# A change to a kernel

A Trainium2 kernel in raw Bass. Each change is traced through the code before it is run; then its result is given, and at the end why.

## The inputs

From the reference program:

~~~python
D_MODEL = 1024
BATCH = 1
SEQ = 256
DEPTH = 2
N_EVEN = (DEPTH + 1) // 2
N_ODD = DEPTH // 2
HEAD_DIM = 64
ATT_HEADS = D_MODEL // (2 * HEAD_DIM)
ATT_WIDTH = ATT_HEADS * HEAD_DIM
ROPE_DIM = HEAD_DIM // 4
ROPE_THETA = 500000.0
DILATED_BRANCHES = ((128, 1), (512, 4), (2048, 16))
ATT_BLOCK = 128
NEG_INF = -1e30
SSM_WIDTH = D_MODEL - ATT_WIDTH
SSM_GROUP = 16
SSM_GROUPS = SSM_WIDTH // SSM_GROUP
SSM_STATE = 64
EVEN_IN = 3 * ATT_WIDTH + SSM_WIDTH
LRU_WIDTH = D_MODEL
LRU_BLOCKS = 4
LRU_BLOCK_DIM = LRU_WIDTH // LRU_BLOCKS
CONV_WIDTH = 4
RG_C = 8.0
FFN_HIDDEN = -(-8 * D_MODEL // (3 * 256)) * 256
NORM_EPS = 1e-6
GRID_W = 64
ROPE_THETA_2 = 10000.0
Q_BLOCK = 128
EPS = 1e-6
N_MIXERS = 2
N_MEM = 256
MEM_HEADS = 4
MEM_HEAD_DIM = 128
MEM_W = MEM_HEADS * MEM_HEAD_DIM
MLA_HEADS = 8
MLA_Q_RANK = 384
MLA_KV_RANK = 256
MLA_NOPE = 128
MLA_ROPE = 64
MLA_V = 128
MLA_IN_W = MLA_Q_RANK + MLA_KV_RANK + MLA_ROPE
GQA_HEADS = 8
GQA_KV_HEADS = 2
GQA_HEAD_DIM = 128
def setup_inputs(seed=0):
    out = dict(first_inputs(seed))
    for name, value in second_inputs(seed + 1).items():
        if name != "x":
            out[name + "_2"] = value
    return out
def setup_inputs(seed=0):
    import zlib
    import numpy as np
    out = dict(_drawn_inputs(seed))
    spreads = {}
    factors = {'s5_a_re': 8.0,
     'rg_conv_b': 2.902,
     'rg_b_r': 8.0,
     'rg_b_i': 8.0,
     'mem_norm_2': 8.0,
     'norm_mix_2': 6.133,
     'memq_norm_2': 8.0,
     'memk_norm_2': 8.0,
     'mla_q_a_norm_2': 8.0,
     'mla_kv_a_norm_2': 8.0,
     'mla_q_norm_2': 8.0,
     'mla_k_norm_2': 8.0,
     'gqa_q_norm_2': 8.0,
     'gqa_k_norm_2': 8.0}
    for name, (base, spread) in spreads.items():
        noise = np.random.default_rng([zlib.crc32(name.encode()), seed]).standard_normal(out[name].shape)
        drawn = base * np.exp(spread * noise) if base else spread * noise
        out[name] = __import__('jax').numpy.asarray(drawn.astype(out[name].dtype))
    for name, factor in factors.items():
        out[name] = (out[name] * factor).astype(out[name].dtype)
    return out
~~~

## The kernel

This version passes the check below. Parts that the changes do not touch are left out, as marked.

~~~python
import numpy as np
import concourse.bass as bass
from concourse import mybir
from collections import namedtuple
from contextlib import ExitStack
F = 2816
CH = 2048
NR = 3
NW = 3
FAST = (2, 4, 6, 8)
NF = len(FAST)
SETS = (3, 6, 9)
NS = 2 * len(SETS)
BANKS = ((0, 1), (6, 7), (4, 5), (0, 2), (1, 3), (6, 7), (2, 4), (3, 5), (0, 1), (6, 4), (7, 5))
# ... lines 15 to 23 left out
def ffn_chunks(gate, up, uo, down, lead):
# ... lines 25 to 36 left out
    for ci in range(11):
        k = 2 * ci
        if ci in FAST:
# ... lines 40 to 94 left out
def pack(inputs, order):
    out = np.zeros((len(order), 128, CH), np.float32)
    for n, pieces in enumerate(order):
        at = 0
# ... lines 99 to 158 left out
    cs, sn = [], []
# ... lines 160 to 178 left out
def numbered(names):
    return {n: i + 1 for i, n in enumerate(names.split())}
# ... lines 181 to 192 left out
SIGNALS = """w0 w1 w2 hi lo used
    c_c c_id c_x0 c_x1 c_p c_i c_t c_B c_C c_m c_S c_bc c_tb c_gr c_mem c_o0 c_o1
    warm fills half fin turn hthi htlo x yg sq var rs hi2 rowsq hsq
    th an fold yhi ylo
# ... lines 197 to 199 left out
    sa sf sfh sr tr thi tlo tu ms eo cb gr gs gsh gsl qa qt qc cu c7 cv j1 j2 n1h n1l neg added0 added1
# ... lines 201 to 213 left out
def program(nc, A, PLAN, NCH):
# ... lines 215 to 223 left out
    with top:
        S = Signals(*[top.enter_context(nc.semaphore("s_" + n)) for n in SIGNALS.split()])
# ... lines 226 to 252 left out
        RAW = sb("RAW", [128, NR, CH])
# ... lines 254 to 369 left out
        def ydst(f, k):
            return (YAh, YAl, k) if k < 12 else (FB[f][0], FB[f][1], k - 12)
# ... lines 372 to 379 left out
        def fold_n(f, g):
            return 11 * f + g + 1
        FAST_AT = [2 * a + j for a in SETS for j in (0, 1)] + [22 + ci for ci in FAST]
        FASTS = {PLAN[FFNS[f]][i]: len(FAST_AT) * f + n for f in range(4) for n, i in enumerate(FAST_AT)}
# ... lines 384 to 394 left out
        def set_n(f, a):
            return len(SETS) * f + SETS.index(a)
# ... lines 397 to 401 left out
        def rests_ready(e, c):
            if c in ADDS:
                e.wait_ge((S.added0, S.added1)[ADDS.index(c)], 16)
# ... lines 405 to 420 left out
        def pe(e):
# ... lines 422 to 532 left out
            def rows_mm(cs, per, nkt, N, src, banks, before=None, hook=None, off=0, keep=None, at=None):
                k = 0
                for ci, c in enumerate(cs):
# ... lines 536 to 551 left out
            def fast_chunk(f, ci, c):
                i, m = FAST.index(ci), FASTS[c]
                hi, lo, j = ydst(f, 2 * ci)
# ... lines 555 to 561 left out
                def half_sum():
                    e.wait_ge(S.tlo, 4 * m + 2)
                    if i == 0:
                        e.wait_ge(S.ylo, fold_n(f, 10))
# ... lines 566 to 584 left out
            def set_mm(f, a, cs, folds):
                n, m0 = set_n(f, a), 4 * FASTS[cs[0]]
                C11, C21 = BANKS[a]
# ... lines 588 to 597 left out
                    return GSh[:, i, w], GSl[:, i, w]
                def add(b, x, w, start=False, stop=False):
                    return mm3(PS[:, b, :], *x, *w, start, stop, not (start or stop))
                def T(i, j, ready):
                    e.wait_ge(S.tlo, m0 + ready)
                    return set_t(f, a, i, j)
                def rows(c, k, t, half, b):
                    o = (k % 2) * 1024 + half * 512
                    return product(c, PS[:, b, :], (HTh, HTl), k, t, slice(o, o + 512), False, k == 7, True)
                def bank_free(b):
                    for g in in_bank(a, b):
                        e.wait_ge(S.ylo, fold_n(f, g))
                rests_ready(e, cs[0])
                bank_free(C11)
                add(C11, Y(0, 0, 0), W(0, 1), start=True)
                rests_ready(e, cs[1])
                add(C11, Y(1, 0, 0), W(1, 1), stop=True).then_inc(S.qa, 1)
                e.wait_ge(S.gsl, 2 * f + 2)
                bank_free(C12)
                add(C12, sum_of(0, 2), T(0, 0, 1), start=True).then_inc(S.qt, 1)
                add(C12, sum_of(1, 2), T(1, 0, 3), stop=True).then_inc(S.qt, 1)
                e.wait_ge(S.cu, n + 1)
                add(C22, sum_of(0, 1), T(0, 1, 2)).then_inc(S.qt, 1)
# ... lines 621 to 633 stand in the diff
                add(C21, Y(0, 1, 1), T(0, 1, 7))
                add(C21, Y(1, 1, 1), T(1, 1, 8))
                e.wait_ge(S.j2, n + 1)
                rests_ready(e, cs[2])
                for t, b in enumerate((C12, C22)):
                    for k in (4, 5):
                        tk = rows(cs[2], k, t, 1, b)
                tk.then_inc(S.used, 1)
                folds()
                rests_ready(e, cs[3])
                for t in range(2):
                    for k in (6, 7):
                        for half in range(2):
                            tk = rows(cs[3], k, t, half, BANKS[a + half][t])
                tk.then_inc(S.used, 1)
            def wide_mm(cs, ed, src_of, before, behind=None, at=0, f=None):
                n, fast = len(cs), f is not None
                def both(c, k, t):
                    hi, lo, j = src_of(k)
                    for half in range(2):
                        o = (k % 2) * 1024 + half * 512
                        tk = product(c, PS[:, 2 * t + half, :], (hi, lo), j, t, slice(o, o + 512), k == 0,
                                     k == 2 * n - 1 or fast and t == 1 and half == 1 and k == 2 * FAST[-1] - 1, fast and k > 2 * FAST[-1])
                    return tk
                for ci, c in enumerate(cs[:-2]):
                    if c in FASTS:
                        before(ci)
                        fast_chunk(f, ci, c)
                        continue
                    rests_ready(e, c)
                    before(ci)
                    for t in range(2):
                        for k in (2 * ci, 2 * ci + 1):
                            tk = both(c, k, t)
                    tk.then_inc(S.used, 1)
                    if ci == at and behind:
                        behind()
                for t in range(2 if ed < 8 else 1):
                    for i in range(4):
                        c = cs[n - 2 + i // 2]
                        if t == 0 and i % 2 == 0:
                            rests_ready(e, c)
                            before(n - 2 + i // 2)
                        if f is not None and i == 0:
                            e.wait_ge(S.cb, 8 * f + 4 * t + 4)
                        if t == 1 and i == 3 and ed < 8:
                            turn(ed, 0)
                        tk = both(c, 2 * n - 4 + i, t)
                        if t == 0 and i == 3:
                            tk.then_inc(S.half, 1)
                        if t == 1 and i % 2:
                            tk.then_inc(S.used, 1)
                if ed == 8:
                    e.wait_ge(S.cb, 8 * f + 8)
                    last_rows(cs, src_of)
# ... lines 689 to 700 left out
            def ffn(f, ed):
                cs = PLAN[FFNS[f]]
                AN = FB[f][4]
                def fold(g):
                    b = FOLD_BANK[g]
                    for h in in_bank(g, b):
                        e.wait_ge(S.ylo, fold_n(f, h))
                    for t in range(2):
                        e.wait_ge(S.an, gt_n(f, g, t))
                        for j in range(2):
                            o = j * 256 + t * 128
                            tk = transp(PS[:, b, o:o + 128], AN[:, g % 2, t, 128 * j:128 * j + 128])
                    tk.then_inc(S.fold, 1)
                def free(g, b):
                    for h in in_bank(g, b):
                        e.wait_ge(S.ylo, fold_n(f, h))
                    for h, t in [(h, BANKS[h].index(b)) for h in range(g) if b in BANKS[h]][-1:]:
                        e.wait_ge(S.an, gt_n(f, h, t))
                def group(g, folds=None):
                    for n, c in enumerate(cs[2 * g:2 * g + 2]):
                        if n and folds:
                            folds()
                        rests_ready(e, c)
                        for t, b in enumerate(BANKS[g]):
                            if n == 0:
                                free(g, b)
                            for k in range(4 * n, 4 * n + 4):
                                w = slice(512 * (k % 4), 512 * (k % 4) + 512)
                                tk = product(c, PS[:, b, :], (HTh, HTl), k, t, w, k == 0, k == 7)
                        tk.then_inc(S.used, 1)
                def two_folds(g):
                    fold(g)
                    fold(g + 1)
                edge_mm(cs[0:2], 4, 512, BANKS[0], ed)
                group(1)
                group(2, lambda: two_folds(0))
                set_mm(f, 3, cs[6:10], lambda: fold(2))
                group(5, lambda: two_folds(3))
                set_mm(f, 6, cs[12:16], lambda: fold(5))
# ... lines 740 to 746 stand in the diff
                    for q in range(4):
                        tk = transp(PS[:, 6 + ri, 128 * q:128 * q + 128], AB[:, ri, 4 * q:4 * q + 4, :].rearrange("p j c -> p (j c)"))
                tk.then_inc(S.bet, 1)
            def direct_terms():
                e.wait_ge(S.pd, PD["CF"])
                e.wait_ge(S.bbe, 2)
                for q in range(4):
                    for ri in range(2):
                        for j in range(4):
                            tk = e.matmul(PS[32 * j:32 * j + 32, 6, 32 * q:32 * q + 32], BS[:, ri, 4 * q + j, :], CFo[:, ri, 4 * q + j, :],
                                          start=q == 0 and ri == 0, stop=q == 3 and ri == 1)
                tk.then_inc(S.k0p, 1)
            def b_u(q):
                if q:
                    e.wait_ge(S.bread, q)
                for half in range(2):
                    if half:
                        e.wait_ge(S.bhalf, q + 1)
                    for par, B in enumerate((BBe, BB)):
                        for ri in range(2):
                            for j in (2 * half, 2 * half + 1):
                                rows, o = slice(32 * j, 32 * j + 32), 256 * half + 128 * ri
                                tk = e.matmul(PS[:, 4 + j % 2, o:o + 128], B[rows, ri, q, :], uT[rows, q, par:256:2],
                                              start=half == 0 and par == 0 and ri == 0, stop=half == 1 and par == 1 and ri == 1)
                    tk.then_inc(S.bu if half else S.bhalf, 1)
            def c_h(q):
# ... lines 773 to 777 left out
                for j in range(4):
                    rows = slice(32 * j, 32 * j + 32)
                    e.matmul(PS[rows, b, 0:128], K0[rows, q, :], uT[rows, q, 0:256:2], start=True, stop=False)
                if q == 0:
                    e.wait_ge(S.pp, PP["CF"])
                for n, i in enumerate((0, 3, 1, 2)):
# ... lines 784 to 856 left out
            def attention_ahead(base, heads, P, PT, Y, ready, fill, pvfree, tfree=None):
                def products(h):
# ... lines 859 to 862 left out
                    for t in range(2):
                        for i, (q, k) in enumerate(parts):
# ... lines 865 to 972 left out
            wide_mm(PLAN["ev_out"], 1, lambda k: (YAh, YAl, EV_OUT[k // 2] + k % 2), ev_ready, ev_behind)
# ... lines 974 to 994 left out
            def first(fn):
# ... lines 996 to 1018 left out
            rows_mm(PLAN["mem01"], 4, 8, 512, MT, (2, 3), first(lambda t: e.wait_ge(S.tg, 3 + t)))
            rows_mm(PLAN["od2"], 4, 8, 512, HT, (0, 1), first(lambda t: e.wait_ge(S.kz, 1 + t)),
                    at={1: [lambda: gain_turn(KZ, "memk0", (4, 5), lambda jp: e.wait_ge(S.tg, 5 + jp))]})
            rows_mm(PLAN["od3"], 4, 8, 512, HT, (6, 7), first(lambda t: e.wait_ge(S.tg, 7 + t)), at={1: [lambda: od_turn(2)]})
            wide_mm(PLAN["od_out"], 3, lambda k: (YAh, YAl, k), out_ready, lambda: od_turn(3))
            ffn(1, 3)
            def c_turn(ks, b):
                for i, k in enumerate(ks):
# ... lines 1027 to 1112 left out
            wide_mm(PLAN["out0"], 5, lambda k: (YAh, YAl, OUT0[k // 2] + k % 2), lambda ci: e.wait_ge(S.ol, 3 + ci), lambda: finish2(8))
# ... lines 1114 to 1143 left out
            wide_mm(PLAN["out1"], 7, lambda k: (YAh, YAl, k), lambda ci: e.wait_ge(S.ol, 9 + ci), lambda: finish3(8))
            ffn(3, 7)
        def act(e):
            n_split = [1]
            def split_hi(c, w=slice(0, CH)):
                e.activation(WH[:, c % NW, w], RAW[:, c % NR, w], ACT.Copy).then_inc(S.hi, 1)
            def feed(c, ed=0):
                while n_split[0] <= min(c + NW, NCH - 1):
                    n = n_split[0]
                    e.wait_ge((S.w0, S.w1, S.w2)[n % NR], 16 * ((n - 1) // NR + 1))
                    if n >= NW:
                        e.wait_ge(S.used, n - NW + 1)
                    if n in ADDS:
                        e.activation(WL[:, n % NW, :], RAW[:, n % NR, :], ACT.Copy, scale=-1.0).then_inc(S.neg, 1)
                    if ed:
                        e.activation(WH[:, n % NW, 0:1024], RAW[:, n % NR, 0:1024], ACT.Copy).then_inc(S.hi2, 1)
# ... lines 1160 to 1197 left out
            def rows_mm(cs, hook=None, last=True):
                for ci, c in enumerate(cs):
# ... lines 1200 to 1203 left out
            def sums_hi(c):
                m = FASTS[c]
                e.wait_ge(S.used, c - 1)
                for q, n in enumerate(T_ORDER):
                    e.wait_ge(S.tr, 4 * m + (2, 3, 3, 4)[q])
                    copy(TSh[:, n, :], TR_[:, n, :]).then_inc(S.thi, 1)
            def wide_mm(cs, ed, behind=None, after=(), at=0, f=None):
                post = 1 <= ed <= 4
                for ci, c in enumerate(cs[:-2]):
                    if ci == at and behind:
                        behind()
                    if f is not None and ci + 1 == FAST[-1]:
                        e.wait_ge(S.ms, 3 * f + 1)
                        copy(FB[f][5][:, 0, :], PS[:, 5, :]).then_inc(S.eo, 1)
                    feed(c)
                    if f is not None and ci + 2 in FAST:
                        sums_hi(cs[ci + 2])
                    if ci < len(after):
                        after[ci]()
                if post:
                    e.wait_ge(S.half, ed)
                    post_squares(ed, 0)
                feed(cs[-2], ed if ed < 8 else 0)
                def second(j):
                    if post and j == 0:
                        e.wait_ge(S.used, cs[-1] + 1)
                        post_squares(ed, 1)
                if ed < 8:
                    turn(ed, 0, second)
            def ffn(f, ed):
# ... lines 1234 to 1244 left out
                def kept(g):
                    e.wait_ge(S.fold, fold_n(f, g))
                    copy(SR[:, g % 2, 384:512], PS[:, FOLD_BANK[g], 128:256]).then_inc(S.sa, 1)
                def fold(g):
                    hi, lo, j = ydst(f, 2 * g)
                    if g in FAST:
                        n = FAST.index(g)
                        kept(g)
                        e.wait_ge(S.sr, 3 * (NF * f + n) + 3)
                        copy(hi[:, j:j + 2, :], pair(FOLD_BANK[g])).then_inc(S.yhi, 1)
                        copy(FB[f][6][:, n, :], SR[:, g % 2, 0:384]).then_inc(S.sfh, 1)
                        return
                    e.wait_ge(S.fold, fold_n(f, g))
                    copy(hi[:, j:j + 2, :], pair(FOLD_BANK[g])).then_inc(S.yhi, 1)
                def forms():
                    for i in range(2):
                        e.wait_ge(S.gs, 8 * f + 4 * i + 4)
                        copy(FB[f][8][:, i, :], (JK[:, 512:1024], FB[f][5][:, 2, :])[i]).then_inc(S.gsh, 1)
                def group(g, *folds):
                    feed(cs[2 * g])
                    feed(cs[2 * g + 1])
                    for g_ in folds:
                        fold(g_)
                    tanh(g)
                def set_hi(a, i):
                    m0 = 4 * FASTS[cs[2 * a]]
                    e.wait_ge(S.used, cs[2 * a - 2 + i])
                    for j in range(2):
                        e.wait_ge(S.tr, m0 + 2 * i + j + 1)
                        copy(set_t(f, a, i, j)[0], TR_[:, 2 * i + j, :]).then_inc(S.thi, 1)
                def late_hi(a, i, j):
                    m0 = 4 * FASTS[cs[2 * a]]
                    e.wait_ge(S.tr, m0 + 5 + 2 * i + j)
                    e.wait_ge(S.qt, 4 * set_n(f, a) + 1 + i + 2 * j)
                    copy(set_t(f, a, i, j)[0], TR_[:, 2 * i + j, :]).then_inc(S.thi, 1)
                def half_of(c, i):
                    n = c + NW
                    if i == 0:
                        assert n_split[0] == n
                        e.wait_ge((S.w0, S.w1, S.w2)[n % NR], 16 * ((n - 1) // NR + 1))
                        e.wait_ge(S.used, c + 1)
                    copy(halves(WH, n, NW, i), halves(RAW, n, NR, i)).then_inc(S.hi if i else S.n1h, 1)
                    n_split[0] = n + i
                def column_set(a, *folds):
                    n = set_n(f, a)
                    C11, C12, C22 = BANKS[a][0], *BANKS[a + 1]
                    half_of(cs[2 * a - 1], 0)
                    e.wait_ge(S.qa, n + 1)
# ... lines 1293 to 1311 stand in the diff
                    tanh(a + 1)
                    feed(cs[2 * a + 3])
                def two_folds(g):
                    fold(g)
                    fold(g + 1)
                edge_mm(cs[0:2], ed)
                tanh(0)
                forms()
                feed(cs[1])
                feed(cs[2])
# ... lines 1322 to 1347 stand in the diff
                    if n:
                        e.wait_ge(S.hsq, n0 + nh * n)
                    for i in range(nh):
                        at = SO[name] + nh * n + i
                        squares(JK[:, d * i:d * i + d], z[:, d * i:d * i + d], d, st[:, at:at + 1]).then_inc(S.hsq, 1)
            def all_squares(out, src, d):
                e.activation(out, src, ACT.Square, scale=d ** -0.5).then_inc(S.hsq, 1)
            def evac(banks, dst, sem, n=512, scaled=True):
                for t in range(2):
                    copy(dst[:, t, 0:n], PS[:, banks[t], 0:n], st[:, 2 + t:3 + t] if scaled else 1.0).then_inc(sem, 1)
            def gain_turn(name, dst, gain, bks, tiles=4):
                for jp in range(tiles // 2):
                    e.wait_ge(S.gturn, GT[name] + jp + 1)
                    copy(dst(2 * jp), pair(bks[jp]), gain).then_inc(S.gout, 1)
            def mem_hi(i):
                for j in range(4):
                    e.wait_ge(S.mt, 4 * i + j + 1)
                    for k in (2 * j, 2 * j + 1):
                        hi, _, kk = mem_tile(i, k)
                        tk = copy(hi[:, kk, :], PS[:, MEM_BANKS[i][j], 256 * (k % 2):256 * (k % 2) + 256], col("mem_norm_2", k))
                    tk.then_inc(S.mhi, 1)
            def mem_squares(i):
                for t in range(2):
# ... lines 1371 to 1404 left out
            e.wait_ge(S.w1, 16)
# ... lines 1406 to 1531 left out
            wide_mm(PLAN["ev_out"], 1, lambda: attn_out(2, 7, 2), (gated,))
# ... lines 1533 to 1637 left out
            wide_mm(PLAN["od_out"], 3, last_heads)
            ffn(1, 3)
            def c_turn(n, ks, b):
                e.wait_ge(S.ct, n)
                for i, k in enumerate(ks):
# ... lines 1643 to 1743 left out
            wide_mm(PLAN["out0"], 5, lambda: attn_group(8, HEADS2, 2, 4))
# ... lines 1745 to 1774 left out
            wide_mm(PLAN["out1"], 7, lambda: attn_group(20, HEADS3, 2, 8))
# ... lines 1776 to 1781 left out
        def dve(e):
# ... lines 1783 to 1785 left out
            def split_lo(c, w=slice(0, CH)):
                e.tensor_tensor(WL[:, c % NW, w], RAW[:, c % NR, w], WH[:, c % NW, w].bitcast(f32), SUB).then_inc(S.lo, 1)
            def feed(c, ed=0):
                while n_split[0] <= min(c + NW, NCH - 1):
# ... lines 1790 to 1793 left out
                    if ed:
                        e.wait_ge(S.hi2, ed)
                        e.tensor_tensor(WL[:, n % NW, 0:1024], RAW[:, n % NR, 0:1024], WH[:, n % NW, 0:1024].bitcast(f32), SUB)
# ... lines 1797 to 1835 left out
            def rows_mm(cs, hook=None):
                for ci, c in enumerate(cs):
# ... lines 1838 to 1840 left out
            def sums(c):
                m = FASTS[c]
                B12, B11, B21, B22 = (RAW[:, c % NR, 512 * n:512 * n + 512] for n in range(4))
                e.wait_ge(S.tlo, 4 * m)
                e.tensor_tensor(TR_[:, 2, :], B22, B12, SUB).then_inc(S.tr, 1)
                e.wait_ge(S.tr, 4 * m + 1)
                e.tensor_tensor(TR_[:, 1, :], TR_[:, 2, :], B11, ADD).then_inc(S.tr, 1)
                e.tensor_tensor(TR_[:, 0, :], B12, B11, SUB).then_inc(S.tr, 1)
                e.wait_ge(S.tr, 4 * m + 2)
                e.tensor_tensor(TR_[:, 3, :], B21, TR_[:, 1, :], SUB).then_inc(S.tr, 1)
            def sums_lo(c):
                m = FASTS[c]
                for q, n in enumerate(T_ORDER):
# ... lines 1854 to 1884 left out
            def wide_mm(cs, ed, behind=None, after=(), at=0, f=None):
                for ci, c in enumerate(cs[:-2]):
                    if ci == at and behind:
                        behind()
                    if f is not None and ci == 0:
                        sums(cs[FAST[0]])
                    if f is not None and ci + 1 == FAST[-1]:
                        combine_first(f)
                    if f is not None and ci == FAST[-1]:
                        combine_second(f, c)
                    feed(c)
                    if f is not None and ci and ci + 3 in FAST:
                        sums(cs[ci + 3])
                    if f is not None and ci + 2 in FAST:
                        sums_lo(cs[ci + 2])
                    if ci < len(after):
                        after[ci]()
                if ed <= 4:
                    e.wait_ge(S.c_bc, 16 * ed)
                    post_gain(ed, 0)
                    post_add(ed, 0)
                    feed(cs[-2], ed)
                    turn(ed, 0, lambda j: post_gain(ed, 1) if j == 0 else None)
                    post_add(ed, 1)
                    return
                e.wait_ge(S.half, ed)
                add(ed, 0)
                if ed < 8:
                    feed(cs[-2], ed)
                    turn(ed, 0)
                    e.wait_ge(S.used, cs[-1] + 1)
                    add(ed, 1)
                    return
                e.wait_ge(S.fin, 1)
                e.tensor_tensor(X[:, 1, 0:512], PS[:, 2, :], X[:, 1, 0:512], ADD).then_inc(S.x, 1)
                e.wait_ge(S.used, cs[-1] + 1)
                for q in range(2):
                    x = X[:, 1, 512 + 256 * q:768 + 256 * q]
                    e.tensor_tensor(x, PS[:, 3, 256 * q:256 * q + 256], x, ADD).then_inc(S.x, 1)
            def ffn(f, ed):
                cs = PLAN[FFNS[f]]
                TH, AN = FB[f][2], FB[f][4]
                def gate(g):
                    p = BANKS[g]
                    for t in range(2):
                        e.wait_ge(S.th, gt_n(f, g, t))
                        if g > 1 and t == 0:
                            e.wait_ge(S.fold, fold_n(f, g - 2))
                        e.scalar_tensor_tensor(AN[:, g % 2, t, :], PS[:, p[t], 256:512], st[:, 2 + t:3 + t], TH[:, g % 2, t, :],
                                               MUL, MUL).then_inc(S.an, 1)
# ... lines 1935 to 1940 stand in the diff
                    e.wait_ge(S.sf, 2 * n + 1)
                    e.tensor_tensor(R[:, 384:512], P[:, 384:512], R[:, 384:512], ADD).then_inc(S.sf, 1)
                    e.wait_ge(S.sf, 2 * n + 2)
                    e.tensor_tensor(R[:, 0:128], R[:, 384:512], P[:, 0:128], SUB).then_inc(S.sr, 1)
                    e.wait_ge(S.sr, 3 * n + 2)
                    e.tensor_tensor(R[:, 256:384], P[:, 256:384], R[:, 0:128], SUB).then_inc(S.sr, 1)
                def fold(g):
                    hi, lo, j = ydst(f, 2 * g)
                    if g in FAST:
                        n = NF * f + FAST.index(g)
                        form_sums(g)
                        e.wait_ge(S.yhi, fold_n(f, g))
                        rest(lo[:, j:j + 2, :], pair(FOLD_BANK[g]), hi[:, j:j + 2, :])
                        e.wait_ge(S.sfh, n + 1)
                        rest(FB[f][7][:, n % NF, :], SR[:, g % 2, 0:384], FB[f][6][:, n % NF, :]).then_inc(S.ylo, 1)
                        return
                    e.wait_ge(S.yhi, fold_n(f, g))
                    rest(lo[:, j:j + 2, :], pair(FOLD_BANK[g]), hi[:, j:j + 2, :]).then_inc(S.ylo, 1)
                def forms():
                    R = SR[:, 0, :].rearrange("p (a b) -> p a b", a=2)
                    out = JK[:, 512:1024], FB[f][5][:, 2, :]
                    for i, k in enumerate((0, 2)):
                        Q = out[i].rearrange("p (n c) -> p n c", c=128)
                        n, r = 8 * f + 4 * i, 2 * f + i
                        if i:
                            e.wait_ge(S.gs, n)
                        e.tensor_tensor(R, HTh[:, k:k + 2, :].bitcast(f32), HTl[:, k:k + 2, :].bitcast(f32), ADD).then_inc(S.gr, 1)
                        e.wait_ge(S.gr, r + 1)
                        e.tensor_tensor(Q[:, 0, :], R[:, 0, 128:256], R[:, 1, 128:256], ADD).then_inc(S.gs, 1)
                        e.tensor_tensor(Q[:, 2, :], R[:, 0, 0:128], R[:, 0, 128:256], SUB).then_inc(S.gs, 1)
                        e.wait_ge(S.gs, n + 1)
                        e.tensor_tensor(Q[:, 1, :], Q[:, 0, :], R[:, 0, 0:128], SUB).then_inc(S.gs, 1)
                        e.wait_ge(S.gs, n + 3)
                        e.tensor_tensor(Q[:, 3, :], R[:, 1, 0:128], Q[:, 1, :], SUB).then_inc(S.gs, 1)
                def forms_lo():
                    out = JK[:, 512:1024], FB[f][5][:, 2, :]
                    for i in range(2):
                        e.wait_ge(S.gsh, 2 * f + i + 1)
                        rest(FB[f][9][:, i, :], out[i], FB[f][8][:, i, :]).then_inc(S.gsl, 1)
                def group(g, *folds):
                    feed(cs[2 * g])
                    feed(cs[2 * g + 1])
                    for g_ in folds:
                        fold(g_)
                    gate(g)
                def set_raw(a, i):
                    c, m0 = cs[2 * a + i], 4 * FASTS[cs[2 * a]]
# ... lines 1988 to 1993 stand in the diff
                def set_rest(a, n, i, j):
                    e.wait_ge(S.thi, 4 * FASTS[cs[2 * a]] + n)
                    hi, lo = set_t(f, a, i, j)
                    rest(lo, TR_[:, 2 * i + j, :], hi).then_inc(S.tlo, 1)
                def late_raw(a, i, j):
                    c, m0 = cs[2 * a + i], 4 * FASTS[cs[2 * a]]
                    B12, B11, B21, B22 = (RAW[:, c % NR, 512 * n:512 * n + 512] for n in range(4))
                    e.wait_ge(S.tlo, m0 + 2 * i + j + 1)
                    if j == 0:
# ... lines 2003 to 2012 stand in the diff
                        e.wait_ge(S.hi, n + 4)
                    else:
                        assert n_split[0] == n
                        e.wait_ge(S.n1h, early[0] + 1)
                        early[0] += 1
                    rest(halves(WL, n, NW, i), halves(RAW, n, NR, i), halves(WH, n, NW, i)).then_inc(S.lo if i else S.n1l, 1)
                    n_split[0] = n + i
# ... lines 2020 to 2027 stand in the diff
                    e.wait_ge(S.c7, n + 1)
                    e.wait_ge(S.qt, 4 * n + 4)
                    e.tensor_tensor(PS[:, C21, :], PS[:, C22, :], M7, ADD).then_inc(S.j1, 1)
                    set_rest(a, 6, 1, 0)
                    late_raw(a, 1, 1)
                    half_rest(cs[2 * a - 1], 1)
                    gate(a - 1)
                    e.wait_ge(S.cv, n + 1)
# ... lines 2036 to 2044 stand in the diff
                    gate(a + 1)
                    feed(cs[2 * a + 3])
                def two_folds(g):
                    fold(g)
                    fold(g + 1)
                turn(ed, 1)
                feed(cs[0] - 1)
                e.wait_ge(S.rowsq, 2 * ed + 2)
                e.wait_ge(S.htlo, htlo_n(ed, 1, 7))
                forms()
                feed(cs[0])
                e.wait_ge(S.rs, RSTD[f"row{ed}"])
                gate(0)
                feed(cs[1])
                forms_lo()
# ... lines 2060 to 2084 stand in the diff
                    for k in (2 * j, 2 * j + 1):
                        hi, lo, kk = mem_tile(i, k)
                        rest(lo[:, kk, :], PS[:, MEM_BANKS[i][j], 256 * (k % 2):256 * (k % 2) + 256], hi[:, kk, :],
                             col("mem_norm_2", k)).then_inc(S.mlo, 1)
            def scaled(name, zs, nh, d):
                e.wait_ge(S.rs, RSTD[name])
                for n, z in enumerate(zs):
                    zv = z.rearrange("p (h d) -> p h d", d=d)
                    r = st[:, SO[name] + nh * n:SO[name] + nh * n + nh]
                    e.tensor_tensor(zv, zv, r.unsqueeze(2).to_broadcast([128, nh, d]), MUL).then_inc(S.nz, 1)
            def head_sum(name, sq, d):
                n = 1024 // d
                e.wait_ge(S.hsq, HSQ[name] + 1)
                e.tensor_reduce(st[:, SO[name]:SO[name] + n], sq.rearrange("p a (h d) -> p (a h) d", d=d), AX.X, ADD).then_inc(S.hsum, 1)
            def reduce_2pi(x, n):
                k = pd.n
                e.tensor_scalar(n, x, 1.0 / TWO_PI, MAGIC, MUL, ADD).then_inc(S.pd, pd.up())
                e.wait_ge(S.pd, pd.n)
                e.tensor_scalar(n, n, MAGIC, None, SUB).then_inc(S.pd, pd.up())
                for cc in (C1, C2, C3):
                    e.wait_ge(S.pd, pd.n)
                    e.scalar_tensor_tensor(x, n, -cc, x, MUL, ADD).then_inc(S.pd, pd.up())
                e.wait_ge(S.pd, pd.n)
                e.tensor_scalar(x, x, 3.1415925, -3.1415925, ALU.min, ALU.max).then_inc(S.pd, pd.up())
# ... lines 2109 to 2301 left out
            wide_mm(PLAN["ev_out"], 1, lambda: attn_lo(2, 7, 2), (gated,))
# ... lines 2303 to 2428 left out
            wide_mm(PLAN["od_out"], 3, last_heads)
            ffn(1, 3)
            def c_lo(n, ks, b):
                e.wait_ge(S.cth, n)
                for i, k in enumerate(ks):
# ... lines 2434 to 2558 left out
            wide_mm(PLAN["out0"], 5, last2)
# ... lines 2560 to 2597 left out
            wide_mm(PLAN["out1"], 7, last3)
            ffn(3, 7)
        def pool(e):
# ... lines 2601 to 2619 left out
            def gain_row(i, ed):
                e.wait_ge(S.x, x_n(ed, 1, 1))
                e.dma_start(BC[:, :], A["rows"][:, 1024 * i:1024 * i + 1024]).then_inc(S.c_bc, 16)
# ... lines 2623 to 2661 left out
            for n, Z in enumerate((Qn, Kn)):
                if n:
                    for i, c in enumerate(ADDS):
# ... lines 2665 to 2686 left out
            e.dma_start(BC[:, :], A["rows"][:, 0:1024]).then_inc(S.c_bc, 16)
# ... lines 2688 to 2707 left out
            e.dma_start(GR[:, :, :], A["rows"][:, 4096:4224].rearrange("p (a d) -> p a d", a=2)).then_inc(S.c_gr, 16)
# ... lines 2709 to 2724 left out
            e.dma_start(GRg[:, :, :], A["rows"][:, 4224:4480].rearrange("p (a d) -> p a d", a=2)).then_inc(S.c_gr, 16)
# ... lines 2726 to 2731 left out
        def sync(e):
            def weights(c):
                if c - NR in ADDS:
                    e.wait_ge(S.hi, c + 1)
                elif c >= NR:
                    e.wait_ge(S.lo, lo_n(c - NR))
                if c - NR in FASTS:
                    m = FASTS[c - NR]
                    e.wait_ge(S.tr, 4 * m + (4 if m % len(FAST_AT) >= NS or m % 2 else 6))
                e.dma_start(RAW[:, c % NR, :], A["w"][c]).then_inc((S.w0, S.w1, S.w2)[c % NR], 16)
# ... lines 2742 to 2781 left out
def kernel(**inputs):
# ... lines 2783 to 2787 left out
    rows = np.concatenate([a["norm_mix_post"][0], a["norm_mix_post"][1], a["norm_ffn_post"][0], a["norm_ffn_post"][1],
                           a["mla_q_norm_2"][0, 128:], a["mla_k_norm_2"][0, 128:], a["gqa_q_norm_2"][0], a["gqa_k_norm_2"][0]])
    arrays = {
        "w": pack(a, order),
        "cols": columns(a),
        "rows": np.ascontiguousarray(np.broadcast_to(rows[None, :], (128, rows.shape[0]))),
# ... lines 2794 to 2806 left out
~~~

## The check

Each version is built for the chip and then run in the instruction-level simulator with its race detector on. The run must end, and the outputs must be finite and agree with the reference within bounds. A version can fail by a data race, a semaphore race, a deadlock, NaN or inf, wrong values, a read of memory that it has not written, or a refusal by the build. The simulator fills memory that was never written with NaN and refuses most reads of bytes that still belong to an earlier tile. The race detector takes semaphore waits and drains, with what follows from them, as order. Queue order serves between TensorE's matmuls and transposes, except in the row-tile case below; on another engine it does not order a compute instruction's write after an earlier compute instruction's read, whatever the distance. It also counts as data races, when nothing orders them, two engines on one PSUM bank and 32-partition quadrant, reads included; two matmuls from different row tiles of one tiling mode into one bank and quadrant; and two Pool instructions in which different Q7 cores both read or both write the same 16 partitions, the cores being counted from each operand's start partition. A wait on an engine's compute instruction covers its earlier compute instructions. Most reads of SBUF or PSUM bytes last written under another tensor's name are refused, padding included.

## Change 1, to the kernel above

~~~diff
--- before.py
+++ after.py
@@ -621,13 +621,14 @@
                 add(C22, sum_of(1, 1), T(1, 1, 4)).then_inc(S.qt, 1)
                 add(C11, Y(0, 1, 0), W(0, 2))
                 add(C11, Y(1, 1, 0), W(1, 2))
+                e.wait_ge(S.n1l, n + 1)
+                for k in (4, 5):
+                    rows(cs[2], k, 0, 0, C11)
                 e.wait_ge(S.j1, n + 1)
                 add(C22, sum_of(0, 0), T(0, 0, 5))
                 add(C22, sum_of(1, 0), T(1, 0, 6)).then_inc(S.qc, 1)
-                e.wait_ge(S.n1l, n + 1)
-                for t, b in enumerate((C11, C21)):
-                    for k in (4, 5):
-                        rows(cs[2], k, t, 0, b)
+                for k in (4, 5):
+                    rows(cs[2], k, 1, 0, C21)
                 e.wait_ge(S.cv, n + 1)
                 add(C12, sum_of(0, 3), W(0, 3)).then_inc(S.used, 1)
                 add(C12, sum_of(1, 3), W(1, 3)).then_inc(S.used, 1)
@@ -740,7 +741,7 @@
                 group(8, lambda: two_folds(6))
                 set_mm(f, 9, cs[18:22], lambda: fold(8))
                 e.wait_ge(S.ylo, fold_n(f, 8))
-                wide_mm(cs[22:], ed + 1, lambda k: ydst(f, k), lambda ci: e.wait_ge(S.ylo, fold_n(f, 9 if ci == FAST[0] else ci)), lambda: two_folds(9), 1, f)
+                wide_mm(cs[22:], ed + 1, lambda k: ydst(f, k), lambda ci: e.wait_ge(S.ylo, fold_n(f, 9 if ci == FAST[0] else ci)), lambda: two_folds(9), 0, f)
             def b_turn():
                 e.wait_ge(S.pd, PD["AB_"])
                 for ri in range(2):
@@ -1293,19 +1294,22 @@
                     if a > SETS[0]:
                         e.wait_ge(S.an, gt_n(f, [g for g in range(a) if C22 in BANKS[g]][-1], 1))
                     copy(PS[:, C22, :], PS[:, C11, :]).then_inc(S.cu, 1)
-                    half_of(cs[2 * a - 1], 1)
                     e.wait_ge(S.qt, 4 * n + 2)
                     copy(FB[f][5][:, 3, :], PS[:, C12, :]).then_inc(S.c7, 1)
                     late_hi(a, 0, 0)
                     late_hi(a, 1, 0)
+                    half_of(cs[2 * a - 1], 1)
                     tanh(a - 1)
                     e.wait_ge(S.qc, n + 1)
                     copy(PS[:, C12, :], PS[:, C22, :]).then_inc(S.cv, 1)
                     late_hi(a, 0, 1)
                     late_hi(a, 1, 1)
+                    first, rest_of = (folds[:1], folds[1:]) if folds[0] not in FAST else ((), folds)
+                    for g in first:
+                        fold(g)
                     feed(cs[2 * a])
                     feed(cs[2 * a + 1])
-                    for g in folds:
+                    for g in rest_of:
                         fold(g)
                     feed(cs[2 * a + 2])
                     tanh(a)
@@ -1322,26 +1326,21 @@
                 tanh(1)
                 feed(cs[3])
                 fold(0)
-                fold(1)
                 set_hi(3, 0)
                 feed(cs[4])
                 set_hi(3, 1)
-                column_set(3, 2)
+                column_set(3, 1, 2)
                 set_hi(6, 0)
-                fold(3)
-                fold(4)
                 feed(cs[10])
                 set_hi(6, 1)
-                column_set(6, 5)
+                column_set(6, 3, 4, 5)
                 set_hi(9, 0)
-                fold(6)
-                fold(7)
                 feed(cs[16])
                 set_hi(9, 1)
-                column_set(9, 8)
+                column_set(9, 6, 7, 8)
                 if f < 3:
                     e.activation(st[:, 60:62], mh[:, 0:2], ACT.Exp)
-                wide_mm(cs[22:], ed + 1, lambda: two_folds(9), at=1, f=f)
+                wide_mm(cs[22:], ed + 1, lambda: two_folds(9), at=0, f=f)
             def head_squares(name, zs, nh, d):
                 n0 = HSQ[name]
                 for n, z in enumerate(zs):
@@ -1935,6 +1934,8 @@
                 def form_sums(g):
                     n, P, R = NF * f + FAST.index(g), PS[:, FOLD_BANK[g], :], SR[:, g % 2, :]
                     e.wait_ge(S.sa, n + 1)
+                    if FAST.index(g):
+                        e.wait_ge(S.ylo, fold_n(f, g - 2))
                     e.tensor_tensor(R[:, 128:256], P[:, 0:128], R[:, 384:512], SUB).then_inc(S.sr, 1)
                     e.tensor_tensor(P[:, 128:256], P[:, 384:512], R[:, 384:512], ADD).then_inc(S.sf, 1)
                     e.wait_ge(S.sr, 3 * n + 1)
@@ -1988,6 +1989,7 @@
                     B12, B11, B21, B22 = (RAW[:, c % NR, 512 * n:512 * n + 512] for n in range(4))
                     if m0 and i == 0:
                         e.wait_ge(S.tlo, m0)
+                    e.wait_ge((S.w0, S.w1, S.w2)[c % NR], 16 * ((c - 1) // NR + 1))
                     e.tensor_tensor(TR_[:, 2 * i, :], B22, B12, SUB).then_inc(S.tr, 1)
                     e.wait_ge(S.tr, m0 + 2 * i + 1)
                     e.tensor_tensor(TR_[:, 2 * i + 1, :], TR_[:, 2 * i, :], B11, ADD).then_inc(S.tr, 1)
@@ -2003,10 +2005,6 @@
                         e.tensor_tensor(TR_[:, 2 * i, :], B12, B11, SUB).then_inc(S.tr, 1)
                     else:
                         e.tensor_tensor(TR_[:, 2 * i + 1, :], B21, TR_[:, 2 * i + 1, :], SUB).then_inc(S.tr, 1)
-                def set_ahead(a, i):
-                    set_raw(a, i)
-                    set_rest(a, 2 * i + 1, i, 0)
-                    set_rest(a, 2 * i + 2, i, 1)
                 def half_rest(c, i):
                     n = c + NW
                     if i:
@@ -2020,8 +2018,6 @@
                 def column_set(a, *folds):
                     n = set_n(f, a)
                     C21, C22, M7 = BANKS[a][1], BANKS[a + 1][1], FB[f][5][:, 3, :]
-                    late_raw(a, 0, 0)
-                    late_raw(a, 0, 1)
                     late_raw(a, 1, 0)
                     half_rest(cs[2 * a - 1], 0)
                     set_rest(a, 5, 0, 0)
@@ -2036,9 +2032,12 @@
                     e.tensor_tensor(PS[:, C22, :], PS[:, C22, :], M7, ADD).then_inc(S.j2, 1)
                     set_rest(a, 7, 0, 1)
                     set_rest(a, 8, 1, 1)
+                    first, rest_of = (folds[:1], folds[1:]) if folds[0] not in FAST else ((), folds)
+                    for g in first:
+                        fold(g)
                     feed(cs[2 * a])
                     feed(cs[2 * a + 1])
-                    for g in folds:
+                    for g in rest_of:
                         fold(g)
                     feed(cs[2 * a + 2])
                     gate(a)
@@ -2060,25 +2059,38 @@
                 feed(cs[2])
                 gate(1)
                 feed(cs[3])
-                set_ahead(3, 0)
+                set_raw(3, 0)
+                set_rest(3, 1, 0, 0)
+                set_rest(3, 2, 0, 1)
+                set_raw(3, 1)
                 fold(0)
-                fold(1)
                 feed(cs[4])
-                set_ahead(3, 1)
-                column_set(3, 2)
-                set_ahead(6, 0)
-                fold(3)
-                fold(4)
+                set_rest(3, 3, 1, 0)
+                set_rest(3, 4, 1, 1)
+                late_raw(3, 0, 0)
+                late_raw(3, 0, 1)
+                column_set(3, 1, 2)
+                set_raw(6, 0)
+                set_rest(6, 1, 0, 0)
+                set_rest(6, 2, 0, 1)
+                set_raw(6, 1)
                 feed(cs[10])
-                set_ahead(6, 1)
-                column_set(6, 5)
-                set_ahead(9, 0)
-                fold(6)
-                fold(7)
+                set_rest(6, 3, 1, 0)
+                set_rest(6, 4, 1, 1)
+                late_raw(6, 0, 0)
+                late_raw(6, 0, 1)
+                column_set(6, 3, 4, 5)
+                set_raw(9, 0)
+                set_rest(9, 1, 0, 0)
+                set_rest(9, 2, 0, 1)
+                set_raw(9, 1)
                 feed(cs[16])
-                set_ahead(9, 1)
-                column_set(9, 8)
-                wide_mm(cs[22:], ed + 1, lambda: two_folds(9), at=1, f=f)
+                set_rest(9, 3, 1, 0)
+                set_rest(9, 4, 1, 1)
+                late_raw(9, 0, 0)
+                late_raw(9, 0, 1)
+                column_set(9, 6, 7, 8)
+                wide_mm(cs[22:], ed + 1, lambda: two_folds(9), at=0, f=f)
             def mem_lo(i):
                 for j in range(4):
                     e.wait_ge(S.mhi, 4 * i + j + 1)
~~~

### Trace

1. Hunks in order.
 - PE `set_mm`: the `n1l` wait and the t=0 rows of `cs[2]`, k=4,5, into C11 move ahead of the `j1` wait; the t=1 rows into C21 stay behind it.
 - PE `ffn`: wide `at` goes from 1 to 0.
 - ACT `column_set`: `half_of(.,1)` moves behind two `late_hi`; one non-fast leading fold goes ahead of the feeds.
 - ACT `ffn`: folds 1, 3, 4, 6, 7 move into `column_set`; `at=0`.
 - DVE `form_sums`: a new `ylo` wait before SR is rewritten.
 - DVE `set_raw`: a new wait on w0/w1/w2.
 - DVE: `set_ahead` removed; `late_raw(a,0,*)` leaves `column_set`; same fold placement as ACT.
 - DVE `ffn`: `set_raw(a,1)` moves ahead of the feed; `at=0`.

2. PE rows into C11. Could they overtake a reader? ACT copies C11 into C22 with `cu`, and PE has already waited `cu >= n+1` before `sum_of(0,1)`. The next reader of C11 is `tanh(a)`. Operands: `n1l` comes from `half_rest(...,0)`, and these are half 0 columns only, as before. The t=1 rows write C21, which DVE writes at `j1`, and they stay behind that wait. They are also non-start accumulations. Closed by `cu` and `n1l`.

3. Does the earlier `n1l` wait close a cycle? DVE reaches `half_rest(.,0)` after `late_raw(a,1,0)`, which needs `tlo >= m0+3`, that is `set_rest` 3, fed by ACT `set_hi(a,1)`. ACT gives `n1h` first thing in its `column_set`, after `used >= c+1` for the chunk before the set. Nothing there needs `qc` or a later PE step. No cycle.

4. `half_of(.,1)`. ACT order is now c7, `late_hi(0,0)` (tr m0+5), `late_hi(1,0)` (tr m0+7), then the half. DVE gives tr m0+7 in `late_raw(1,0)` at the start. It then goes through `set_rest` 5, j1, `set_rest` 6 and `late_raw(1,1)` before `half_rest(.,1)`. None of these needs the moved `hi`. The order of `hi` increments is unchanged, since no other split lies between.

5. `set_raw(3,1)` before `feed(cs[4])`. It reads RAW of cs[7], which the feed used to wait for. With consecutive chunks the load goes to the slot of cs[4], and sync waits for that chunk's `lo`. `feed(cs[3])` has split through cs[6], so that `lo` exists. The new wait uses the feed's own formula `16 * ((c - 1) // NR + 1)`. The middle set: cs[13] follows cs[10], while `column_set(3)` ended with splits through cs[12]. The last: cs[19] follows cs[16], with splits through cs[18]. Loads of cs[9] and cs[10] wait for tr m0+6 and m0+8, both given in set 3. The next load on the same w semaphore waits for these reads, so the count is unambiguous. It closes.

6. TR_ and the counts. `set_raw(a,0)` gives tr m0+1,2; `set_raw(a,1)` m0+3,4; late i=0 m0+5,6; late i=1 m0+7,8. This is the former numbering, so ACT's `m0 + 5 + 2*i + j` and sync's 4m+6 and 4m+4 hold. Rows 2,3 of TR_ are rewritten before `set_rest` 1,2, but those read rows 0,1. The previous users of rows 2,3 are covered by `tlo >= m0` at i==0. For m0=0 no earlier set has used them. `late_raw(a,0,0)` still waits tlo m0+1 and the next m0+2.

7. Does deferring folds starve PE? For set 3, fold 1 now follows `cv` and the late work. The printed `bank_free` calls cover C11=0 and C12=1; fold 0 is still done earlier. FOLD_BANK and `in_bank` are left out. A fold placed in its group's own first bank would be 6 for fold 1, 0 and 1 for folds 3 and 4, and 2 and 3 for folds 6 and 7. Against sets on {0,2,1,3}, {2,4,3,5} and {6,4,7,5} these never meet. The actual table cannot be confirmed; no printed line places a deferred fold in its set's banks.

8. Later PE folds. Fold 2 runs after the `used` of cs[8]; ACT and DVE do fold 1 even before `feed(cs[6])`, so a `ylo` wait on fold 1 could be met. In set 6, fold 3 precedes the feeds and fold 4 follows feeds needing only `used` of cs[12], cs[13], given before `folds()`. In set 9 fold 6 is in FAST, so all three follow feeds of cs[18], cs[19], also consumed before PE's fold 8. Group 5 and group 8 take banks through `free`, which waits `ylo`. No cycle in the printed order.

9. SR reuse. Folds 6 and 8 share SR row 0 and are now close. ACT `kept(8)` writes columns 384:512; ACT fold 6 has waited `sr` 3n+3, which follows DVE's reads of those columns. DVE's new writes of 0:384 follow its own `rest` read by queue only, and on DVE such a write after read needs a wait or an explicit drain. The added `ylo >= fold_n(f, g-2)` supplies it, since fold 6's `rest` increments `ylo`. For g=4 and 6 likewise. ACT's read for `sfh` was already waited.

10. Destinations. The set's T tiles could alias a deferred fold's Y columns. The passing order wrote fold 1 before `set_hi(3,1)` and kept the result for the wide product, so T and that destination are disjoint. The same holds for folds 3, 4 and 6, 7 with sets 6 and 9. Order on `yhi`, `ylo`, `sa`, `sfh` remains 0 to 10.

11. `tr` used to imply that DVE fold 1 was done when ACT copied into C22; now it does not. That matters only if fold 1 lies in bank 3, which is in the omitted table. Fold 0 is likewise no longer implied by `tr`; in bank 0 it is protected by `bank_free(C11)` ahead of `qa`.

12. `at=0`. PE does chunk cs[22] (already split by `feed(cs[19])`), then folds 9 and 10, whose gates are finished in `column_set(9)`. ACT and DVE do these folds before feeding cs[22]. PE's fold needs nothing from that feed. The first wide writes to banks 0..3 follow `ylo >= fold_n(f, 8)`, covering folds 6, 7, 8. DVE `sums(cs[24])` comes after; its chunk was split by `feed(cs[21])`. Closed.

13. Weighing. The riskiest new access is the early RAW read in `set_raw(a,1)`, closed by the new w wait; next the SR rewrite, closed by `ylo`. The remaining exposure is the hidden bank table for folds 1, 3, 4, 6, 7, where a bad bank would give a deadlock or a bank race. The printed lines point to no fault, so a pass is forecast.

Verdict before the run: it passes the check (chance of passing: 80 in 100).

### Result

The version passed the check.

## Why change 1 passed

A near version failed with a data race:

~~~text
RaceCondition: Single-core race (core 0)
READ(RAW) without proper synchronization with prior op WRITE(RAW) that updates s_w1 to 128, but this READ only waited on s_w1 >= 112. The prior op is SDMA packets on HWDGE queue of SP (qSPDynamicHW) engines 0,1,2,3,4,5,6,7,8,9,10,11,12,13,14,15 (#33 on engine 0).
Prior Instruction I-106 :  SP DMACopy wait:S[s_tr]>=6 out=[dt.float32@RAW_set+2048:[[6144, 128], [1, 2048]]] in=[dt.float32@in_w_set+5767168:[[2048, 128], [1, 2048]]] queue=qSPDynamicHW mode=Copy oob_is_err=True cce_op=AluOpType.bypass single_packet=False ant_dge_precooked=True  update:S[s_w1]+=16
[cut]
~~~

From that version to this one (the hunks that bear on the fault; 3 others are left out):

~~~diff
--- before.py
+++ after.py
@@ -1275,5 +1276,5 @@
                 def late_hi(a, i, j):
                     m0 = 4 * FASTS[cs[2 * a]]
-                    e.wait_ge(S.tr, m0 + 5 + i + 2 * j)
+                    e.wait_ge(S.tr, m0 + 5 + 2 * i + j)
                     e.wait_ge(S.qt, 4 * set_n(f, a) + 1 + i + 2 * j)
                     copy(set_t(f, a, i, j)[0], TR_[:, 2 * i + j, :]).then_inc(S.thi, 1)
@@ -2019,5 +2019,4 @@
                     n = set_n(f, a)
                     C21, C22, M7 = BANKS[a][1], BANKS[a + 1][1], FB[f][5][:, 3, :]
-                    late_raw(a, 0, 0)
                     late_raw(a, 1, 0)
                     half_rest(cs[2 * a - 1], 0)
@@ -2027,5 +2026,4 @@
                     e.tensor_tensor(PS[:, C21, :], PS[:, C22, :], M7, ADD).then_inc(S.j1, 1)
                     set_rest(a, 6, 1, 0)
-                    late_raw(a, 0, 1)
                     late_raw(a, 1, 1)
                     half_rest(cs[2 * a - 1], 1)
@@ -2071,4 +2068,6 @@
                 set_rest(3, 3, 1, 0)
                 set_rest(3, 4, 1, 1)
+                late_raw(3, 0, 0)
+                late_raw(3, 0, 1)
                 column_set(3, 1, 2)
                 set_raw(6, 0)
@@ -2079,4 +2078,6 @@
                 set_rest(6, 3, 1, 0)
                 set_rest(6, 4, 1, 1)
+                late_raw(6, 0, 0)
+                late_raw(6, 0, 1)
                 column_set(6, 3, 4, 5)
                 set_raw(9, 0)
@@ -2087,4 +2088,6 @@
                 set_rest(9, 3, 1, 0)
                 set_rest(9, 4, 1, 1)
+                late_raw(9, 0, 0)
+                late_raw(9, 0, 1)
                 column_set(9, 6, 7, 8)
                 wide_mm(cs[22:], ed + 1, lambda: two_folds(9), at=0, f=f)
~~~

The easiest place to break is the release of a RAW slot by a bare count. `weights` reloads the slot of an even set chunk once `S.tr` reaches `4 * m + 6`, so the sixth `tr` increment of a set must come from the last DVE read of that chunk.

Here `late_raw(3, 0, 0)` and `late_raw(3, 0, 1)` stand before `column_set(3, 1, 2)`. They give 5 and 6, and `late_raw(a, 1, 0)` gives 7. ACT matches with `m0 + 5 + 2 * i + j`.

The near version ran `late_raw(a, 0, 0)`, `late_raw(a, 1, 0)`, then `late_raw(a, 0, 1)`. Six was therefore reached by a read of the other chunk, while B21 of the even chunk was still unread.

The message fits. Offset 5767168 / 262144 is chunk 22, slot 1, bringing `s_w1` to 128, and the wait printed on its DMA is `s_tr` >= 6; the `S.lo` wait in `weights` covers the split of the slot's previous chunk, not the reads in `late_raw`. Chunk 19 is the slot's previous tenant, with `s_w1` at 112. The unprinted reader is likely `late_raw(3, 0, 1)`.

The rule comes from the code's count and the message. The Trainium skill's DMA page gives completion semaphores as the ordering for a DMA. The sets at 6 and 9 had the same order; their failure is not run.

On a chip. No chip run of this version is shown, and a pass in the simulator leaves that open.

The trace in hindsight. The forecast was right. Step 6 decided it: i=0 gives m0+5 and m0+6, so sync's 4m+6 holds.

Step 6 is also false in part: "Rows 2,3 of TR_ are rewritten before `set_rest` 1,2". `set_raw(3, 1)` stands after `set_rest(3, 1, 0, 0)` and `set_rest(3, 2, 0, 1)`. The numbering is unaffected.

Step 13 ranks the early `set_raw` read first, but the near run broke on the count that step 6 settled.

Steps 7 and 11 rested on the left-out `FOLD_BANK`, and step 7 on a guessed placement. The pass settles for the checker that no deferred fold raced or deadlocked.

To carry over. When reads that increment a shared counter are reordered or moved, check that the bare count of that counter waited on by the buffer's refill DMA is still reached no earlier than at the last such read of that buffer, and that the other waiters' formulas follow the new order.
